# A change to a kernel

A Trainium2 kernel in raw Bass. Each change is traced through the code before it is run; then its result is given, and at the end why.

## The inputs

From the reference program:

~~~python
D_MODEL = 1024
BATCH = 1
SEQ = 512
DEPTH = 1
GRID_W = 64
CTX_LEN = 256
N_FOURIER_GROUPS = 4
FOURIER_GROUP_W = 128
FOURIER_W = N_FOURIER_GROUPS * FOURIER_GROUP_W
N_HEADS = 8
QK_NOPE = 64
QK_ROPE = 32
HEAD_QK = QK_NOPE + QK_ROPE
V_DIM = 64
Q_LORA = 256
KV_LORA = 128
MLA_W = N_HEADS * V_DIM
N_BRANCH = 2
D_FF = 4 * D_MODEL
D_IN = FOURIER_W + Q_LORA + KV_LORA + QK_ROPE + N_BRANCH * D_MODEL
ROPE_THETA = 10000.0
Q_BLOCK = 128
EPS = 1e-6
D_MIX = D_MODEL
D_CONV = D_MIX // 2
D_MLSTM = D_MIX - D_CONV
N_HEADS_2 = 4
HEAD_DIM = D_MLSTM // N_HEADS_2
CONV_WIDTH = 31
QK_CONV_WIDTH = 4
CHUNK = 128
N_GROUPS = 4
EXPERTS_PER_GROUP = 8
N_EXPERTS = N_GROUPS * EXPERTS_PER_GROUP
TOP_K = 2
D_EXPERT = D_MODEL // 2
MOE_BLOCK = 256
F_BIAS_LO = 3.0
F_BIAS_HI = 6.0
D_IN_2 = 2 * D_CONV + 4 * D_MLSTM + 2 * N_HEADS_2
_drawn_inputs = setup_inputs
def setup_inputs(seed=0):
    out = dict(first_inputs(seed))
    for name, value in second_inputs(seed + 1).items():
        if name != "x":
            out[name + "_2"] = value
    return out
def setup_inputs(seed=0):
    import zlib
    import numpy as np
    out = dict(_drawn_inputs(seed))
    spreads = {}
    factors = {'ctx': 3.928,
     'norm1_g': 4.459,
     'b_gate': 8.0,
     'q_norm_g': 8.0,
     'kv_norm_g': 8.0,
     'q_gain': 8.0,
     'k_gain': 8.0,
     'conv_b_2': 3.221,
     'conv_ln_g_2': 4.904,
     'conv_ln_b_2': 4.77,
     'qk_conv_b_2': 5.825,
     'mlstm_norm_g_2': 3.062,
     'norm_ffn_g_2': 2.908,
     'router_group_b_2': 8.0,
     'router_expert_b_2': 5.622,
     'final_norm_g_2': 2.806}
    for name, (base, spread) in spreads.items():
        noise = np.random.default_rng([zlib.crc32(name.encode()), seed]).standard_normal(out[name].shape)
        drawn = base * np.exp(spread * noise) if base else spread * noise
        out[name] = __import__('jax').numpy.asarray(drawn.astype(out[name].dtype))
    for name, factor in factors.items():
        out[name] = (out[name] * factor).astype(out[name].dtype)
    return out
~~~

## The kernel

This version passes the check below. Parts that the changes do not touch are left out, as marked.

~~~python
from contextlib import ExitStack
import concourse.bass as bass
from concourse import mybir
import numpy as np
F32 = mybir.dt.float32
FR = mybir.dt.float32r
BF = mybir.dt.bfloat16
I32 = mybir.dt.int32
U32 = mybir.dt.uint32
ALU = mybir.AluOpType
ACT = mybir.ActivationFunctionType
AX = mybir.AxisListType
P = 128
T = 512
TC = 256
D = 1024
DK = 8
EPS = 1e-6
NEXP = 32
# ... lines 20 to 23 left out
def rope_tables():
    rows = T // 64
    row = np.repeat(np.arange(rows, dtype=np.float32), 64)
    col = np.tile(np.arange(64, dtype=np.float32), rows)
# ... lines 28 to 40 left out
def constants():
# ... lines 42 to 57 left out
    ch = 2 * np.pi * ((i[:, None] * i[None, :]) % P) / P
# ... lines 59 to 76 left out
    at, n = {}, 0
    for name, w in VECTORS:
        at[name] = n
        n += w
    return at, n
def unit_table():
    units, at = [], {}
# ... lines 84 to 87 left out
        for half in range(2):
            put(("mod", j), "ada_w", 4 * half, 4 * half + 4, 512 * j, 512 * j + 512)
    def wide(key, w, k0, k1, n0, n1, step=256):
# ... lines 91 to 106 left out
    for ch in range(4):
# ... lines 108 to 120 left out
class Book:
# ... lines 122 to 127 left out
    def up(self, name, by, key):
# ... lines 129 to 134 left out
        assert self.real or key not in self.value, key
        assert not self.real or self.value[key] == (name, n), (key, name, n)
        self.value[key] = (name, n)
    def also(self, name, key):
        self.name(key, name, self.count[name])
    def done(self, *key):
        if key == (None,):
            return None, 0
        if not self.real:
            return None, 0
        name, n = self.value[key]
        return self.sem(name), n
class Engine:
    def __init__(self, book, name, e):
        self.book, self.name, self.e, self.s, self.seen = book, name, e, name, {}
    def stage(self, name):
        self.s = f"{self.name}_{name}"
    def inc(self, *key, on=None):
        return self.book.up(f"{self.name}_{on}" if on else self.s, 1, (self.name,) + key if key else None)
    def also(self, *key):
        self.book.also(self.s, (self.name,) + key)
    def own(self):
        n = self.book.count.get(self.s, 0)
        return (self.book.sem(self.s), n) if self.book.real and n else (None, 0)
    def land(self, sem, *key):
        return self.book.up("dma_" + sem, 16, ("dma",) + (key or (sem,)))
    def wait_ge(self, sem, value):
        if sem is not None and value > 0 and self.seen.get(id(sem), 0) < value:
            self.e.wait_ge(sem, value)
            self.seen[id(sem)] = value
class Bank:
    def __init__(self, i, t, before):
        self.i, self.t, self.before = i, t, before
# ... lines 168 to 172 left out
        self.at = {}
        self.freed, self.held, self.turn = [(None,)] * len(self.tiles), set(), 0
    def take(self, key, freed, hold=False):
        while self.turn in self.held:
            self.turn = (self.turn + 1) % len(self.tiles)
        i = self.turn
        self.turn = (i + 1) % len(self.tiles)
        assert key not in self.at, key
        b = Bank(i, self.tiles[i], self.freed[i])
        self.freed[i] = freed
        if hold:
            self.held.add(i)
        self.at[key] = b
        return b
# ... lines 187 to 194 left out
def build(nc, A, out, ctx):
    def sb(name, shape, dt=F32):
        return ctx.enter_context(nc.sbuf_tensor(name, shape, dt))
    book = Book(lambda name: ctx.enter_context(nc.semaphore(name)))
    done = book.done
# ... lines 200 to 203 left out
    def at(name, off, shape, dt=F32):
        made[name] = made.get(name, 0) + 1
        t = nc.alloc_sbuf_tensor_at(f"{name}{made[name]}", [P] + list(shape), dt, offset=base0 + 4 * off, align_bytes=4)
        return t[tuple(slice(None) for _ in range(len(shape) + 1))]
    O_HH, O_CST, O_SCR, O_RST, O_RAW, O_HL, PH = 4096, 12288, 13648, 14672, 15184, 21328, 33616
# ... lines 209 to 236 left out
    sqs = sb("sqs", [P, 512])
    nst = sb("nst", [P, 4, 4])
    dmax, vsum = sb("dmax", [P, 16]), sb("vsum", [P, 16])
    scr = at("scr", O_SCR, [2, 512])
    rst = at("rst", O_RST, [512])
    mod_sum = {j: (sqs, rst)[j % 2] for j in range(4, 12)}
    xT = at("xT", 0, [DK, T])
    hH, hL = at("hH", O_HH, [DK, T], FR), at("hL", O_HH + 4096, [DK, T], FR)
    hd_ = nc.dram_tensor("h_scratch", [T, D], F32, kind="Internal").ap()
    od = nc.dram_tensor("sum_scratch", [T, D], F32, kind="Internal").ap()
    ps = Banks([ctx.enter_context(nc.psum_tensor(f"ps{i}", [P, 512], F32)) for i in range(8)])
    def col(name, i=0):
        return vec[:, columns[name] + i:columns[name] + i + 1]
# ... lines 250 to 259 left out
    half_ring = [Place(O_HL + 4096 * i) for i in range(3)]
    units = []
    FIRST_RAW = {3: PH + 4096, 4: PH + 12192, 5: PH + 10144, 9: PH + 8192}
    FIRST_HALF = {8: (PH, PH + 2048), 9: (PH + 4096, PH + 15520)}
    def stream(view, k, n, split=True):
        u = Unit()
        u.n, u.view, u.split = len(units), view, split
        w = k * n
        if u.n in FIRST_RAW:
            r = Place(FIRST_RAW[u.n])
        else:
            r = raw_ring.pop(0)
            raw_ring.append(r)
        u.place = r.off
# ... lines 274 to 279 stand in the diff
                h = Place(hi)
            else:
# ... lines 282 to 295 stand in the diff
                half_ring.append(half_ring.pop(0))
        if i == order["wo"][0]:
            FIRST_RAW[i], FIRST_RAW[i + 1], FIRST_RAW[i + 2] = O_HH, O_HH + 2048, O_RST
            while half_ring[0].off != O_HL:
                half_ring.append(half_ring.pop(0))
# ... lines 301 to 311 stand in the diff
        k, n = (2, 1024) if what == "d" else (4, 512)
        return [stream(A["experts"][x, 2 * "gud".index(what) + h], k, n) for h in range(2)]
    half_ring.append(Place(third.off))
    U_E = {("g", 0): expert_units("g", 0)}
    raw_ring.append(Place(PH + 6144))
    half_ring.append(Place(PH + 12288))
    U_E["u", 0] = expert_units("u", 0)
    for x in range(1, NEXP):
        if x == 2:
            raw_ring.append(Place(PH + 8192))
# ... lines 322 to 346 left out
    QH = [at("QH", o, [512], FR) for o in (O_HH + 7680, PH + 15872)]
    QL = [at("QL", o, [512], FR) for o in (PH + 15360, O_HL + 11264)]
    ropet = at("ropet", PH + 5632, [4, 64])
    kt, qt = at("kt", O_HL, [6, 768]), at("qt", O_HL + 4608, [4, 768])
    KH = [at("KH", O_HL + 8192 + 768 * i, [768], FR) for i in range(2)]
    KL = [at("KL", O_HL + 9728 + 768 * i, [768], FR) for i in range(2)]
    krr, Gb = at("krr", O_HL + 7680, [6, 32]), at("Gb", PH + 5888, [2, 32])
    mxs = at("mxs", O_HL + 11904, [2, 2, 4])
# ... lines 355 to 362 stand in the diff
    wif = at("wif", PH + 16528, [8, 8])
    sg = acc
    lsq = [scr[:, 0, :], scr[:, 1, :], at("lsq", O_HL + 8192, [512]), at("lsq", O_HL + 8704, [512])]
    MIXED = 20
    COMING = (4, 5, 0, 1, 2, 3, 6, 7)
    diag = [C("dftc")[:, 0:128], C("dftc")[:, 128:256]]
    brow = rowbuf[0:1, :]
    g5 = at("g5", O_HL + 8192, [5, 512])
# ... lines 371 to 400 left out
    p12, q12, b12, u12 = keep[:, 8:16], tmp("q12", 8), tmp("b12", 8), tmp("u12", 8)
# ... lines 402 to 420 left out
    Y, Ysq = at("Y", O_HL, [4, 1024]), at("Ysq", O_HL + 4096, [4, 1024])
    SC = float(96) ** -0.5
    so = {n: ctx.enter_context(nc.semaphore("o_" + n)) for n in ("ld", "xg", "pe", "act", "dve", "st", "sl", "tab", "step", "one", "made")}
    def tri(w, x):
        return [(w[0], x[0]), (w[0], x[1]), (w[1], x[0])]
    def wx(u, m0, mw, hi, lo, n0=0, n1=T, nk=8):
# ... lines 427 to 430 left out
    def hs(h):
        return slice(256 * h, 256 * h + 256)
# ... lines 433 to 448 left out
    NORMS = {0: (8, 512, oneD, 0), 1: (8, 256, oneD, 1), 2: (2, 512, oneQ, 0), 3: (1, 512, oneK, 0),
             4: (1, 256, oneK, 0), 5: (8, 512, oneD, 0), 6: (8, 512, oneD, 0), 11: (4, 512, one5, 0),
             12: (8, 512, oneD, 0)}
    SPREADS = [0, 1, 2, 3, 4, 5, 6, "h0", 11, "h2"]
    SPREADS2 = ["h1", "h3"]
    HOLD = {U_WO[0]: "prepared", U_F[0]: None, U_CG[1]: None}
    def pe_program(p):
# ... lines 456 to 485 left out
        def sums(n, d):
            nd, width, one, _ = NORMS[n]
# ... lines 488 to 496 left out
        def spread(s, width, freed, hold=False):
# ... lines 498 to 502 left out
        def total(n):
# ... lines 504 to 509 left out
            last = width // 128 - 1
# ... lines 511 to 606 left out
        def first(k):
# ... lines 608 to 643 left out
        for key, mw, m0 in (("kv", 128, 0), ("kr", 32, 128)):
# ... lines 645 to 684 left out
        for half, n in enumerate(U_WF):
# ... lines 686 to 781 left out
        def scores(h):
            r = h % 2
            p.wait_ge(*done("act", "shift", h))
# ... lines 785 to 817 left out
        for half, n in enumerate(U_WO):
# ... lines 819 to 828 left out
        def project(name, ns, hi, lo, ready, norm=None):
            by_k(name, ns[0:1], (0, 1), hi, lo, 8, ready, "dve")
            p.also("use", ns[0])
            for c, n in enumerate(ns):
                u = units[n]
                if c == 0:
                    continue
                if norm and c == 3:
                    last_two(name, n, hi, lo, norm)
                    continue
                p.wait_ge(*done("dve", "lo", n))
                for m in (2 * c, 2 * c + 1):
                    b = ps.take((name, m), ("dve", name, m))
                    p.wait_ge(*done(*b.before))
                    mm(e, b.t[:, :], wx(u, (m % 2) * 128, 128, hi, lo), p.inc(name, m))
# ... lines 844 to 849 stand in the diff
                bs = [ps.take(("up", 0, m), ("dve", "u2", 0, m)) for m in range(4)]
                for n in ns:
                    p.wait_ge(*done("dve", "lo", n))
                for b in bs:
                    p.wait_ge(*done(*b.before))
                first_by_halves([(b, ("up", 0, m), 128, lambda k, u=units[ns[m // 2]], m0=(m % 2) * 128:
                                  (u.hi[:, k, m0:m0 + 128], u.lo[:, k, m0:m0 + 128])) for m, b in enumerate(bs)], 5)
                for n in ns:
                    p.also("use", n)
# ... lines 859 to 864 stand in the diff
                    m = 2 * c + mi
                    b = ps.take(("up", ch, m), ("dve", "u2", ch, m))
# ... lines 867 to 874 stand in the diff
        u = units[U_CG[0]]
        first = [(("ig",), 36, lambda k: (wifH[:, k, :], wifL[:, k, :]), ("act", "lf0"))]
        first += [(("cg", m), 128, lambda k, m=m: (u.hi[:, k, 128 * m:128 * m + 128], u.lo[:, k, 128 * m:128 * m + 128]),
                   ("act", "cg", m)) for m in range(2)]
        bs = [ps.take(key, freed) for key, _, _, freed in first]
# ... lines 880 to 883 left out
        first_by_halves([(b, key, mw, w) for b, (key, mw, w, _) in zip(bs, first)], 6)
        p.also("use", U_CG[0])
        def product(name, n, m, by):
            u = units[n]
            b = ps.take((name, m), (by, name, m))
            p.wait_ge(*done("dve", "lo", n))
            p.wait_ge(*done(*b.before))
            mm(e, b.t[:, :], wx(u, (m % 2) * 128, 128, hH, hL), p.inc(name, m))
            if m % 2:
                p.also("use", n)
        for name, ns, by in (("cg", U_CG, "act"), ("ca", U_CA, "dve"), ("qk", U_QK, "act")):
# ... lines 895 to 910 left out
        def convolve(n):
            for _ in range(n):
# ... lines 913 to 918 left out
                e.matmul(b.t[:, :], diag[j % 2], up[:, 3, j:j + 512], start=(j == MIXED), stop=(j == 30)).then_inc(
# ... lines 920 to 922 left out
        def value(c, i):
            u = units[U_V[c]]
            b = ps.take(("vN", c, i), ("act", "vN", c, i))
            p.wait_ge(*done("dma", "br"))
# ... lines 927 to 1142 left out
        def turn_x(x):
            for q in range(2):
                b = ps.take(("x4", x, q), ("dve", "xL", x, q))
                p.wait_ge(*done("dma", "xg", x))
# ... lines 1147 to 1213 left out
    def act_program(p):
        e = p.e
        ahead, at_ = 2, [0]
        def convert(n):
            u = units[n]
            at_[0] = n + 1
# ... lines 1220 to 1227 stand in the diff
                for key in AFTER[n]:
                    p.wait_ge(*done(*key))
            e.activation(u.hi, u.raw, ACT.Copy).then_inc(*p.inc("hi", n, on="hi"))
        def use(n):
            while at_[0] <= min(n + ahead, len(units) - 1) and not (at_[0] in HOLD and at_[0] > n):
                convert(at_[0])
        def row(j):
# ... lines 1235 to 1237 left out
            if j != MODS[0]:
                p.wait_ge(*done("pe", "modT", MODS[MODS.index(j) - 1]))
            e.activation(rowbuf[:, :], ps["mod", j].t[0:4, :], ACT.Copy).then_inc(*p.inc("row", j))
        def square(n, d, src, *before):
            p.wait_ge(*done(*before) if d < 2 else done("pe", "sum", n, d - 2))
            e.activation(scr[:, d % 2, 0:NORMS[n][1]], src, ACT.Square).then_inc(*p.inc("sq", n, d))
        def root(n):
            nd, width, _, place = NORMS[n]
# ... lines 1246 to 1249 left out
        def square_next(n, d, src, *before):
            p.wait_ge(*done("dve", "sqa", n, d - 2) if d > 2 else done(*before))
            e.activation(scr[:, d % 2, :] if d else sqs[:, :], src, ACT.Square).then_inc(*p.inc("sq", n, d))
        def root_next(n):
            e.activation(warm[:, :], eps[:, :], ACT.Sqrt).then_inc(*p.inc("warm", n))
        def squares(n, src):
            width = NORMS[n][1]
            for d in range(8):
                if d == 0:
                    p.wait_ge(*done("pe", "sum", 0, 7) if n else (None, 0))
                else:
                    p.wait_ge(*done("dve", "sqa", n, d - 2) if d > 2 else done("dve", "nl", 0, 8 - d) if n else (None, 0))
                e.activation(scr[:, d % 2, 0:width] if d else sqs[:, 0:width], src(d), ACT.Square).then_inc(*p.inc("sq", n, d))
        def rounded(n, ds, width, shift, hi):
            for d in ds:
                p.wait_ge(*done("dve", "ns", n, d))
                if shift:
                    e.activation(hi(d), scr[:, d % 2, 0:width], ACT.Identity, bias=shift(d)).then_inc(*p.inc("nh", n, d))
                else:
                    e.activation(hi(d), scr[:, d % 2, 0:width], ACT.Copy).then_inc(*p.inc("nh", n, d))
        def copy(out_, in_, by):
            e.activation(out_, in_, ACT.Copy).then_inc(*by)
        p.stage("start")
        e.dma_start(vec[:, :], A["vec"]).then_inc(*p.land("vec"))
        e.dma_start(cst, A["cst"]).then_inc(*p.land("cst"))
        p.wait_ge(*done("dma", "vec"))
        e.activation(sil[:, :], cols("c", 16), ACT.Sigmoid).then_inc(*p.inc("sig"))
        convert(0)
        p.wait_ge(*done("pool", "one"))
# ... lines 1279 to 1288 left out
        p.wait_ge(*done("dma", "x"))
# ... lines 1290 to 1351 left out
        for half, n in enumerate(U_WF):
# ... lines 1353 to 1411 left out
        def prepare(h):
# ... lines 1413 to 1415 left out
            for j0, w in ((0, 512), (4, 256)):
                p.wait_ge(*done("pe", "kh", h, j0))
                e.activation(KH[r][0:96, j0 * 128:j0 * 128 + w], ps["kh", h, j0].t[0:96, 0:w], ACT.Copy,
                             scale=col("k_gain")[0:96]).then_inc(*p.inc("khh", h, j0))
            p.wait_ge(*done("pe", "qh", h))
            e.activation(QH[r][0:96, :], ps["qh", h].t[0:96, :], ACT.Copy, scale=col("q_gain")[0:96]).then_inc(
                *p.inc("qhh", h))
        def shift(h):
            p.wait_ge(*done("pe", "mT", h))
            e.activation(QH[h % 2][96:97, :], ps["mT", h].t[0:1, :], ACT.Copy, scale=-1.0).then_inc(*p.inc("shift", h))
        def exponents(h):
            if h > 1:
                p.wait_ge(*done("pe", "v", h - 2))
            for j in range(6):
                p.wait_ge(*done("pe", "st", h, j))
                e.activation(PT[h % 2][:, j, :], ps["st", h, j].t[:, :], ACT.Exp, scale=SC).then_inc(*p.inc("e", h, j))
# ... lines 1432 to 1448 left out
        for half, n in enumerate(U_WO):
# ... lines 1450 to 1453 left out
        def project_normed(name, ns, norm, before, shift):
# ... lines 1455 to 1461 left out
            def square_half(m, h):
                p.wait_ge(*done("dve", name, m, *part(h)))
                p.wait_ge(*done("dve", "sqa", norm, m - 2))
                e.activation(scr[:, m % 2, hs(h)], xT[:, m, hs(h)], ACT.Square).then_inc(*p.inc("sq", norm, m, *part(h)))
# ... lines 1466 to 1469 left out
            def rounded_half(ds, h):
                for d in ds:
                    p.wait_ge(*done("dve", "ns", norm, d, *part(h)))
                    if shift:
                        e.activation(hH[:, d, hs(h)], scr[:, d % 2, hs(h)], ACT.Identity, bias=shift(d)).then_inc(
                            *p.inc("nh", norm, d, *part(h)))
                    else:
                        e.activation(hH[:, d, hs(h)], scr[:, d % 2, hs(h)], ACT.Copy).then_inc(
# ... lines 1478 to 1489 left out
        project_normed("out", U_OUT, 5, lambda m: ("dve", "mrg", 6 + m), lambda d: modc[:, 24 + d, 0:1])
        p.stage("mlp")
        p.wait_ge(*done("pool", "z32"))
        e.activation(wifs[:, :, :], z32[:, 0:8].unsqueeze(2).broadcast_to([P, 8, 40]), ACT.Copy).then_inc(*p.inc("wif0"))
        p.wait_ge(*done("dma", "wif"))
# ... lines 1495 to 1518 stand in the diff
        p.stage("mix")
        ahead = 1
        use(U_CG[1])
        b = ps["ig",]
        p.wait_ge(*done("pe", "ig"))
        e.activation(ig, b.t[0:4, :], ACT.Identity, bias=col("b_i")[0:4]).then_inc(*p.inc("ig"))
        e.activation(lf, b.t[32:36, :], ACT.Identity, bias=col("b_f")[0:4]).then_inc(*p.inc("lf0"))
# ... lines 1526 to 1529 left out
        e.activation(t0_, t0_, ACT.Exp, scale=-1.0).then_inc(*p.inc("t0", 1))
# ... lines 1531 to 1543 left out
        e.activation(em, em, ACT.Exp, scale=-1.0).then_inc(*p.inc("em"))
        use(U_CA[1])
        def gated(m):
            p.wait_ge(*done("dve", "cv", m))
            p.wait_ge(*done("dve", "qkc", m - 2) if m > 1 else done("dve", "nl", 6, 6 + m))
# ... lines 1549 to 1566 left out
        def keys(h):
            p.wait_ge(*done("pe", "kT", h))
            p.wait_ge(*done("dve", "cols"))
            for c in range(3):
                ins = e.activation(kw[h][:, c, :], ps["kT", h].t[:, c * 128:(c + 1) * 128], ACT.Copy,
                                   scale=wcol[:, c, h:h + 1])
# ... lines 1573 to 1576 left out
        def centred(h):
            p.wait_ge(*done("pe", "zc", h))
            e.activation(z[h], ps["zc", h].t[:, :], ACT.Square).then_inc(*p.inc("zs", h))
# ... lines 1580 to 1711 left out
        def gated(x):
# ... lines 1713 to 1716 left out
            for q in range(2):
                e.activation(yb[x % 3][:, q * 512:(q + 1) * 512], ps["ed", x, q].t[:, :], ACT.Copy,
                             scale=gsl[:, x:x + 1]).then_inc(*p.inc("y", x, q))
# ... lines 1720 to 1757 left out
    def dve_program(p):
        e = p.e
        ahead, at_ = 2, [0]
        def convert(n):
            u = units[n]
            at_[0] = n + 1
            if not u.split:
                return
            p.wait_ge(*done("act", "hi", n))
            e.tensor_tensor(u.lo, u.raw, u.hi.bitcast(F32), ALU.subtract).then_inc(*p.inc("lo", n, on="lo"))
        def use(n):
            while at_[0] <= min(n + ahead, len(units) - 1) and not (at_[0] in HOLD and at_[0] > n):
                convert(at_[0])
# ... lines 1771 to 1807 left out
        def spread(s, col_, nt):
            own, dst = (SPREADS2, sqs) if s in SPREADS2 else (SPREADS, rst)
# ... lines 1810 to 1818 left out
        def inverse(n):
            _, width, _, place = NORMS[n]
# ... lines 1821 to 1832 left out
        def normed(n, src, gain, shift, hi, lo, before, d0=0, d1=8):
            nd, width, _, _ = NORMS[n]
# ... lines 1835 to 1852 left out
        def plain(n, src, dst, gain):
            nd, width, _, _ = NORMS[n]
# ... lines 1855 to 1858 left out
        def copy(out_, in_, by):
            e.tensor_copy(out_, in_).then_inc(*by)
        def TT(out_, a, b, op, *key):
            e.tensor_tensor(out_, a, b, op).then_inc(*p.inc(*key))
        def TS(out_, a, s1, s2, op0, op1=None, key=()):
# ... lines 1864 to 1877 left out
        def scale(o):
# ... lines 1879 to 2003 left out
        for n, (project, _, i) in enumerate(todo):
# ... lines 2005 to 2063 left out
        for half, n in enumerate(U_WO):
# ... lines 2065 to 2081 left out
        def last_two(name, n, scale, before, norm, gain, shift):
# ... lines 2083 to 2092 left out
            def inverse_half(h):
# ... lines 2094 to 2097 left out
                p.wait_ge(*done("pe", "spread", SPREADS[SPREADS.index(norm) - 1]))
                e.tensor_tensor(rst[:, hs(h)].rearrange("p (i c) -> p i c", i=2), ident.unsqueeze(1).broadcast_to([P, 2, 128]),
                                c.unsqueeze(2).broadcast_to([P, 2, 128]), ALU.mult).then_inc(*p.inc("spr", norm, *part(h)))
            def scaled(d, h):
# ... lines 2102 to 2106 left out
                else:
                    p.wait_ge(*done("dve", "nl", norm, d - 2, *part(h)))
# ... lines 2109 to 2111 left out
            def lower_half(d, h):
                p.wait_ge(*done("act", "nh", norm, d, *part(h)))
                if shift:
                    e.scalar_tensor_tensor(out=hL[:, d, hs(h)], in0=scr[:, d % 2, hs(h)], scalar=shift(d),
                                           in1=hH[:, d, hs(h)].bitcast(F32), op0=ALU.add, op1=ALU.subtract).then_inc(
                        *p.inc("nl", norm, d, *part(h)))
                else:
                    e.tensor_tensor(hL[:, d, hs(h)], scr[:, d % 2, hs(h)], hH[:, d, hs(h)].bitcast(F32), ALU.subtract).then_inc(
# ... lines 2120 to 2139 left out
                scaled(d, 0)
                lower_half(d - 1, 0)
            lower_half(7, 0)
            for d in range(8):
                scaled(d, 1)
# ... lines 2145 to 2156 stand in the diff
                        add_square(norm, m - 1)
                    p.wait_ge(*done("pe", name, m))
                    if before:
                        p.wait_ge(*done("dve", before, m))
                    if scale:
                        e.scalar_tensor_tensor(out=xT[:, m, :], in0=b.t[:, :], scalar=scale(m), in1=xT[:, m, :],
# ... lines 2163 to 2168 stand in the diff
        for q in range(2):
# ... lines 2170 to 2187 stand in the diff
        use(U_CG[1])
        p.wait_ge(*done("act", "t0", 2))
        e.scalar_tensor_tensor(out=lf, in0=lf, scalar=0.0, in1=t0_, op0=ALU.min, op1=ALU.subtract).then_inc(*p.inc("lf"))
        p.wait_ge(*done("dve", "lf"))
        p.wait_ge(*done("pool", "z4"))
# ... lines 2193 to 2196 left out
        TT(aa, ig, bc, ALU.subtract, "aa")
        for c in range(4):
            sl = slice(c * 128, (c + 1) * 128)
            l = c * 128 + 127
            p.wait_ge(*p.own())
# ... lines 2202 to 2209 left out
        def convolve(n):
            for _ in range(n):
                m, j = next(taps)
                wc = col("conv_w_2", j * 4 + m)
                if j == 0 and m < 3:
                    p.wait_ge(*done("dve", "ca", m))
                    e.tensor_scalar(acc[:, m, :], up[:, m, 0:512], wc, col("conv_b_2", m), ALU.mult, ALU.add).then_inc(
# ... lines 2217 to 2235 left out
        for c, n in enumerate(U_QK):
            use(n)
            convolve(2 if c else 3)
            for m in (2 * c, 2 * c + 1):
# ... lines 2240 to 2242 left out
                for j in range(1, 4):
                    p.wait_ge(*p.own())
# ... lines 2245 to 2529 left out
        p.wait_ge(*done("dma", "fg"))
        for i in range(4):
            f = fs[:, 4 + i:5 + i]
            p.wait_ge(*done("act", "frt", i))
            e.reciprocal(f, f).then_inc(*p.inc("f2", i))
            p.wait_ge(*done("dve", "f2", i))
            e.scalar_tensor_tensor(out=Y[:, i, :], in0=Y[:, i, :], scalar=f, in1=fgb, op0=ALU.mult, op1=ALU.mult).then_inc(
                *p.inc("res", i))
    def pool_program(p):
# ... lines 2539 to 2542 left out
        ins.then_inc(*p.inc("one"))
# ... lines 2544 to 2547 left out
        def k_scale(i):
            p.wait_ge(*done("dve", "krc", i))
            p.wait_ge(*done("dve", "krr", 2))
            e.tensor_tensor(heads(kt[:, i, :], 8)[:, :, 64:96], krr[:, i:i + 1, :].broadcast_to([P, 8, 32]),
                            ssk[:, i, :].unsqueeze(2).broadcast_to([P, 8, 32]), ALU.mult).then_inc(*p.inc("kr", i))
        def q_scale(i):
# ... lines 2554 to 2556 left out
            p.wait_ge(*done("dma", "Gb"))
            e.tensor_tensor(g, qv[:, :, 64:96], Gb[:, 0:1, :].broadcast_to([P, 8, 32]), ALU.mult).then_inc(*p.inc("qg", i))
            p.wait_ge(*done("pool", "qg", i))
            p.wait_ge(*done("dma", "rope"))
            e.tensor_tensor(qv[:, :, 64:96], g, ropet[:, i:i + 1, 0:32].broadcast_to([P, 8, 32]), ALU.mult).then_inc(
                *p.inc("qc", i))
            sn = ropet[:, i:i + 1, 32:64].rearrange("p t (a s j) -> p t a s j", a=2, s=2)
            for s_ in range(2):
                e.tensor_tensor(swapped(m_, s_), swapped(g, 1 - s_), sn[:, :, :, s_, :].broadcast_to([P, 8, 2, 8]),
                                ALU.mult).then_inc(*p.inc("qm", i, s_))
            p.wait_ge(*done("pool", "qm", i, 1))
            e.tensor_tensor(qv[:, :, 64:96], qv[:, :, 64:96], m_, ALU.add).then_inc(*p.inc("qr", i))
        p.wait_ge(*done("dve", "use", U_MOD[11][1]))
        e.memset(V[:, :, :, 1, :], 1.0).then_inc(*p.inc("V"))
        for i in range(4):
# ... lines 2572 to 2577 stand in the diff
        e.memset(qkp[:, :, 0:3], 0.0).then_inc(*p.inc("z2"))
        p.wait_ge(*done("pe", "mlp"))
        for j in range(MIXED, 31):
            if j > MIXED + 1:
                p.wait_ge(*done("pe", "conv", j - 2))
            e.tensor_scalar(diag[j % 2], ident, col("conv_w_2", j * 4 + 3), None, ALU.mult).then_inc(*p.inc("diag", j))
        p.stage("route")
        p.wait_ge(*done("pe", "var", 3))
        e.tensor_copy(triB, C("tri")).then_inc(*p.inc("tri"))
        e.tensor_copy(oneB, one1[:, :]).then_inc(*p.inc("bf"))
        p.stage("moe")
        def gather(x):
# ... lines 2590 to 2592 left out
            else:
# ... lines 2594 to 2597 left out
                p.wait_ge(*done("dma", "hd", 3))
# ... lines 2599 to 2603 left out
        for x in range(NEXP):
# ... lines 2605 to 2607 left out
            p.wait_ge(*(done("dma", "yb", x - 1) if x else done("dma", "od")))
# ... lines 2609 to 2614 left out
    def sp_program(p):
        e = p.e
        p.stage("start")
        def load(n):
# ... lines 2619 to 2625 left out
            if n == U_E["g", 1][1]:
                p.wait_ge(*done("dma", "xg", 0))
            if n == FIFTH:
                p.wait_ge(*done("dve", "tab", 1))
            if n == U_E["d", 0][0]:
                p.wait_ge(*done("dma", "od"))
# ... lines 2632 to 2638 left out
            e.dma_start(u.flat, u.view).then_inc(*p.land("raw%d" % u.place, "u", n))
        for n in range(4):
            load(n)
        e.dma_start(xT, A["x"]).then_inc(*p.land("x"))
        for n in range(4, 10):
            load(n)
        e.dma_start(ctxT, A["ctx"]).then_inc(*p.land("c"))
# ... lines 2646 to 2652 left out
        for i in range(4):
            p.wait_ge(*done("dve", "res", i))
            e.dma_start(out[0, i * 128:(i + 1) * 128, :], Y[:, i, :]).then_inc(*p.land("out", "out", i))
# ... lines 2656 to 2669 left out
    def overflow(p, body, first):
        e = p.e
        if book.real:
            n = e.value_load(ovi[0:1, 8:9], min_val=0, max_val=NOV)
            def blocks(j):
# ... lines 2675 to 2739 left out
    def o_act(e, j):
# ... lines 2741 to 2749 left out
        for q in range(2):
            e.activation(OYB[:, q * 512:(q + 1) * 512], banks[5 + q][:, :], ACT.Copy,
                         scale=gsl[:, NEXP + j:NEXP + j + 1]).then_inc(o, 1)
    def o_lists(e):
# ... lines 2754 to 2757 left out
        def ready():
            e.wait_ge(so["step"], made[0])
        def tt(out_, a, b, op):
            then(e.tensor_tensor(out_, a, b, op))
        def ts(out_, a, s1, s2, op0, op1=None):
# ... lines 2763 to 2846 left out
    block = ctx.enter_context(nc.Block())
    @block.tensor
    def _(e):
        pe_program(Engine(book, "pe", e))
    @block.scalar
    def _(e):
        act_program(Engine(book, "act", e))
    @block.vector
    def _(e):
        dve_program(Engine(book, "dve", e))
    @block.gpsimd
    def _(e):
        pool_program(Engine(book, "pool", e))
    @block.sync
    def _(e):
# ... lines 2862 to 2867 left out
def kernel(**inputs):
# ... lines 2869 to 2881 left out
    units, _ = unit_table()
    streamed = np.zeros((len(units), P, 2048), np.float32)
    for i, (name, k0, k1, n0, n1) in enumerate(units):
# ... lines 2885 to 2897 left out
    for name, n in VECTORS:
# ... lines 2899 to 2902 left out
        elif name in ("b_i", "b_f"):
            c0 = 3072 if name == "b_i" else 3076
# ... lines 2905 to 2923 left out
~~~

## The check

Each version is built for the chip and then run in the instruction-level simulator with its race detector on. The run must end, and the outputs must be finite and agree with the reference within bounds. A version can fail by a data race, a semaphore race, a deadlock, NaN or inf, wrong values, a read of memory that it has not written, or a refusal by the build. The simulator fills memory that was never written with NaN and refuses most reads of bytes that still belong to an earlier tile. The race detector takes semaphore waits and drains, with what follows from them, as order. Queue order serves between TensorE's matmuls and transposes, except in the row-tile case below; on another engine it does not order a compute instruction's write after an earlier compute instruction's read, whatever the distance. It also counts as data races, when nothing orders them, two engines on one PSUM bank and 32-partition quadrant, reads included; two matmuls from different row tiles of one tiling mode into one bank and quadrant; and two Pool instructions in which different Q7 cores both read or both write the same 16 partitions, the cores being counted from each operand's start partition. A wait on an engine's compute instruction covers its earlier compute instructions. Most reads of SBUF or PSUM bytes last written under another tensor's name are refused, padding included.

## Change 1, to the kernel above

~~~diff
--- before.py
+++ after.py
@@ -274,6 +274,7 @@
         u.flat = at("raw", r.off, [2048])[:, 0:w]
         u.raw = u.flat.rearrange("p (k n) -> p k n", k=k)
         u.raw_before, r.last = r.last, u
+        u.blocks, u.half_keys = None, []
         if split:
             if u.n in FIRST_HALF:
                 hi, lo = FIRST_HALF[u.n]
@@ -282,14 +283,20 @@
                 h = half_ring.pop(0)
                 half_ring.append(h)
                 hi, lo = h.off, h.off + 2048
+            u.half_off = hi
             u.hi = at("whi", hi, [w], FR).rearrange("p (k n) -> p k n", k=k)
             u.lo = at("wlo", lo, [w], FR).rearrange("p (k n) -> p k n", k=k)
-            u.half_before, h.last = h.last, u
+            u.half_keys = [("pe", "use", h.last.n)] if h.last else []
+            h.last = u
         units.append(u)
         return u.n
+    BLOCKS = ("a11", "s2", "s1", "s3", "a12", "a22", "s4")
+    block_user = {}
     table, order = unit_table()
     unsplit = [n for j in range(4, 12) for n in order["mod", j]]
     third = half_ring[2]
+    WINOGRAD = {n: ch for ch in range(1, 4) for n in order["up", ch]}
+    BEHIND = {n for ch in range(1, 4) for n in order["dn", ch]}
     for i, (name, k0, k1, n0, n1) in enumerate(table):
         if i == order["g"][0]:
             while half_ring[0].off != O_HL + 4096:
@@ -301,11 +308,36 @@
         if i == order["cg"][0]:
             half_ring.remove(third)
         w = (k1 - k0) * (n1 - n0)
+        if i in WINOGRAD:
+            u = units[stream(A["streamed"][i, :, 0:w], k1 - k0, n1 - n0, False)]
+            c = order["up", WINOGRAD[i]].index(i)
+            if i == order["up", 1][0]:
+                block_user.update({(h.off - O_HL) // 1024 + j: ("pe", "use", h.last.n) for h in half_ring for j in range(4)})
+            first = (half_ring[0].off - O_HL) // 1024 + 7 * c
+            u.split, u.blocks = True, []
+            for j in range(7):
+                b = (first + j) % 12
+                hi = at("bhi", O_HL + 1024 * b, [4, 128], FR)
+                u.blocks.append((hi, at("blo", O_HL + 1024 * b + 512, [4, 128], FR), block_user[b]))
+                block_user[b] = ("pe", "block", i, j)
+            if c == 3:
+                half_ring.append(half_ring.pop(0))
+            continue
         stream(A["streamed"][i, :, 0:w], k1 - k0, n1 - n0, name != "dfts" and i not in unsplit)
+        if i in BEHIND:
+            b0 = (units[i].half_off - O_HL) // 1024
+            units[i].half_keys = sorted({block_user[b0 + j] for j in range(4)})
+            block_user.update({b0 + j: ("pe", "use", i) for j in range(4)})
     U_MOD = {j: order["mod", j] for j in range(12)}
     U_Q, U_KV, U_F, U_DFT, U_WF = order["q"][0], order["kv"][0], order["f"], order["dft"], order["wf"]
     U_G, U_WO, U_OUT = order["g"], order["wo"], order["out"]
     U_UP, U_DN = [order["up", ch] for ch in range(4)], [order["dn", ch] for ch in range(4)]
+    STEPS = [(n, None, 4 * c + 3) for c, n in enumerate(U_DN[0])]
+    STEP_AT = {n: 4 * c for c, n in enumerate(U_DN[0])}
+    for ch in range(1, 4):
+        for n in U_UP[ch] + U_DN[ch]:
+            STEP_AT[n] = STEPS[-1][2] + 1
+            STEPS += [(n, j, STEP_AT[n] + j) for j in range(7)] if n in WINOGRAD else [(n, None, STEP_AT[n] + 3)]
     U_QK, U_CG, U_CA, U_V, U_O, U_OUT2 = (order[n] for n in ("qk", "cg", "ca", "v", "o", "out2"))
     MODS = MOD_FIRST
     def expert_units(what, x):
@@ -355,8 +387,19 @@
     ssk, ssq = at("ssk", O_HL + 7936, [6, 8]), at("ssq", O_HL + 7984, [4, 8])
     krss = at("krss", O_HL + 8016, [6])
     wkvb = at("wkvb", PH + 15232, [1024])
-    UH = [at("UH", PH + 8192 * i, [8, 512], FR) for i in range(2)]
-    UL = [at("UL", PH + 8192 * i + 4096, [8, 512], FR) for i in range(2)]
+    UH, UL = at("UH", PH, [8, 512], FR), at("UL", PH + 4096, [8, 512], FR)
+    TH = [at("TH", PH + 8192 + 2048 * i, [4, 256], FR) for i in range(4)]
+    TL = [at("TL", PH + 9216 + 2048 * i, [4, 256], FR) for i in range(4)]
+    freed = [at("freed", O_HH + 4096 * i, [DK, T])[:, 0:4, 256:512] for i in (1, 0)]
+    tsum = [freed[0], freed[1], freed[0], freed[1]]
+    S1, S2, S3, S4 = (freed[i // 2][:, :, 128 * (i % 2):128 * (i % 2) + 128] for i in range(4))
+    p1s, u2s, w34 = rst[:, 0:256], rst[:, 256:512], sqs.rearrange("p (i t) -> p i t", i=2)
+    quad = scr.rearrange("p m t -> p (m t)")
+    def block_source(n, j):
+        r = units[n].raw
+        return (r[:, 0:4, 0:128], S2, S1, S3, r[:, 4:8, 0:128], r[:, 4:8, 128:256], S4)[j]
+    def block_low(n, j):
+        return ("dve", "lo", n) if j == 6 else ("dve", "low", n, j)
     up, acc = at("up", PH, [4, 542]), at("acc", PH + 2168, [4, 512])
     qkp, qkc = at("qkp", PH + 4216, [8, 515]), at("qkc", PH + 8336, [8, 512])
     vN, og = at("vN", PH + 12432, [4, 512]), at("og", PH + 14480, [4, 512])
@@ -844,6 +887,35 @@
                 p.also("use", n)
         project("out", U_OUT, hH, hL, lambda k: ("dve", "mrg", k), 5)
         p.stage("mlp")
+        def seven(ch, c, n):
+            a = ps.take(("a", ch, c), ("dve", "u2s", ch, c))
+            b = ps.take(("b", ch, c), ("dve", "c22", ch, c))
+            d = ps.take(("d", ch, c), ("dve", "c11", ch, c))
+            f = ps.take(("f", ch, c), ("dve", "c1221", ch, c))
+            b11, b21, b22 = ((hH[:, a:a + 4, t:t + 256], hL[:, a:a + 4, t:t + 256]) for a, t in ((0, 0), (4, 0), (4, 256)))
+            t1, t2, t3, t4 = ((TH[i], TL[i]) for i in range(4))
+            def product(j, bank, half, right):
+                hi, lo, _ = units[n].blocks[j]
+                p.wait_ge(*done(*block_low(n, j)))
+                for k in range(4):
+                    for i, (l, r) in enumerate(tri((hi[:, k, :], lo[:, k, :]), (right[0][:, k, :], right[1][:, k, :]))):
+                        ins = e.matmul(bank.t[:, hs(half)], l, r, start=(k == 0 and i == 0), stop=(k == 3 and i == 2))
+                ins.then_inc(*p.inc("block", n, j))
+            p.wait_ge(*done(*a.before))
+            product(0, a, 0, b11)
+            p.wait_ge(*done("dve", "tl", 1))
+            product(1, a, 1, t2)
+            p.wait_ge(*done(*b.before))
+            product(2, b, 0, t1)
+            p.wait_ge(*done("dve", "tl", 2))
+            product(3, b, 1, t3)
+            p.wait_ge(*done(*d.before))
+            product(4, d, 0, b21)
+            p.wait_ge(*done("dve", "tl", 3))
+            p.wait_ge(*done(*f.before))
+            product(5, f, 1, t4)
+            product(6, f, 0, b22)
+            p.also("use", n)
         for ch in range(4):
             if ch == 0:
                 ns = U_UP[0][0:2]
@@ -859,6 +931,9 @@
             for c, n in enumerate(U_UP[ch]):
                 if ch == 0 and c < 2:
                     continue
+                if n in WINOGRAD:
+                    seven(ch, c, n)
+                    continue
                 u = units[n]
                 p.wait_ge(*done("dve", "lo", n))
                 for mi in range(2):
@@ -867,8 +942,7 @@
                     p.wait_ge(*done(*b.before))
                     mm(e, b.t[:, :], wx(u, mi * 128, 128, hH, hL), p.inc("up", ch, m))
                 p.also("use", n)
-            project("dn%d" % ch, U_DN[ch], UH[ch % 2], UL[ch % 2], lambda k: ("dve", "ul", ch, k),
-                    6 if ch == 3 else None)
+            project("dn%d" % ch, U_DN[ch], UH, UL, lambda k: ("dve", "ul", ch, k), 6 if ch == 3 else None)
             p.also("chunk", ch)
         p.also("mlp")
         p.stage("mix")
@@ -1220,8 +1294,8 @@
             if not u.split:
                 return
             p.wait_ge(*done("dma", "u", n))
-            if u.half_before:
-                p.wait_ge(*done("pe", "use", u.half_before.n))
+            for key in u.half_keys:
+                p.wait_ge(*done(*key))
             if HOLD.get(n):
                 p.wait_ge(*done("pe", HOLD[n]))
             if n in AFTER:
@@ -1495,24 +1569,54 @@
         p.wait_ge(*done("act", "wif0"))
         for q in range(2):
             copy(wifH[:, :, 32 * q:32 * q + 4], wif[:, :, 4 * q:4 * q + 4], p.inc("wif", q))
+        step = [0]
+        def ready(last):
+            while step[0] < len(STEPS) and STEPS[step[0]][2] <= last:
+                n, j, _ = STEPS[step[0]]
+                step[0] += 1
+                if j is None:
+                    if n >= at_[0]:
+                        convert(n)
+                    continue
+                at_[0] = n + 1
+                hi, _, before = units[n].blocks[j]
+                p.wait_ge(*(done("pool", BLOCKS[j], n) if j in (1, 2, 3, 6) else done("dma", "u", n)))
+                p.wait_ge(*done(*before))
+                copy(hi, block_source(n, j), p.inc("high", n, j))
+        def seven(ch, c, n):
+            g = STEP_AT[n]
+            p.wait_ge(*done("pe", "block", n, 1))
+            if n != U_UP[1][0]:
+                p.wait_ge(*done("dve", "c11", *((ch, c - 1) if c else (ch - 1, 3))))
+            copy(p1s, ps["a", ch, c].t[:, 0:256], p.inc("p1s", ch, c))
+            for j in range(6):
+                ready(g + j + 11)
+            p.wait_ge(*done("dve", "c1221", ch, c))
+            e.activation(quad, quad, ACT.Relu).then_inc(*p.inc("r", ch, c))
+            p.wait_ge(*done("act", "r", ch, c))
+            p.wait_ge(*done("pe", "chunk", ch - 1))
+            e.activation(UH[:, 2 * c:2 * c + 2, :], scr[:, :, :], ACT.Square).then_inc(*p.inc("uh2", ch, c))
+            e.activation(quad, quad, ACT.Square).then_inc(*p.inc("us", ch, c))
+            ready(g + 17)
         for ch in range(4):
-            q = ch % 2
             for c, n in enumerate(U_UP[ch]):
+                if n in WINOGRAD:
+                    seven(ch, c, n)
+                    continue
                 use(n)
                 for m in (2 * c, 2 * c + 1):
                     p.wait_ge(*done("pe", "up", ch, m))
-                    if m > 1:
-                        p.wait_ge(*done("dve", "ul", ch, m - 2))
-                    else:
-                        p.wait_ge(*done("dve", "ul", ch - 1, 6 + m) if ch else done("dve", "nl", 5, 6 + m))
+                    p.wait_ge(*done("dve", "ul", ch, m - 2) if m > 1 else done("dve", "nl", 5, 6 + m))
                     e.activation(scr[:, m % 2, :], ps["up", ch, m].t[:, :], ACT.Relu).then_inc(*p.inc("u1", ch, m))
                     p.wait_ge(*done("dve", "u2", ch, m))
-                    if ch > 1:
-                        p.wait_ge(*done("pe", "chunk", ch - 2))
-                    copy(UH[q][:, m, :], scr[:, m % 2, :], p.inc("uh", ch, m))
+                    copy(UH[:, m, :], scr[:, m % 2, :], p.inc("uh", ch, m))
             if ch < 3:
-                for n in U_DN[ch]:
-                    use(n)
+                for c, n in enumerate(U_DN[ch]):
+                    ready(STEP_AT[n] + 11)
+                    if ch == 0 and c < 2:
+                        for i in (2 * c, 2 * c + 1):
+                            p.wait_ge(*done("pool", "t", i))
+                            copy(TH[i], tsum[i], p.inc("th", i))
             else:
                 project_normed("dn3", U_DN[3], 6, lambda m: ("dve", "ul", 3, 6 + m), None)
         convert(U_CG[1])
@@ -2145,12 +2249,12 @@
                 if d:
                     lower_half(d - 1, 1)
             lower_half(7, 1)
-        def project(name, ns, scale, before, norm=None, gain=None, shift=None):
+        def project(name, ns, scale, before, norm=None, gain=None, shift=None, coming=None, behind=None):
             for c, n in enumerate(ns):
                 if norm and c == 3:
                     last_two(name, n, scale, before, norm, gain, shift)
                     continue
-                use(n)
+                (coming or use)(n)
                 for m in (2 * c, 2 * c + 1):
                     b = ps[name, m]
                     if norm and m > 1:
@@ -2163,6 +2267,8 @@
                                                op0=ALU.mult, op1=ALU.add).then_inc(*p.inc(name, m))
                     else:
                         TT(xT[:, m, :], xT[:, m, :], b.t[:, :], ALU.add, name, m)
+                if behind:
+                    behind(c)
         project("out", U_OUT, lambda m: modc[:, 16 + m, 0:1], None, 5, lambda d: A2[:, d:d + 1],
                 lambda d: modc[:, 24 + d, 0:1])
         p.stage("mlp")
@@ -2170,18 +2276,72 @@
             p.wait_ge(*done("act", "wif", q))
             TT(wifL[:, :, 32 * q:32 * q + 4], wif[:, :, 4 * q:4 * q + 4], wifH[:, :, 32 * q:32 * q + 4].bitcast(F32),
                ALU.subtract, "wif", q)
+        step = [0]
+        def ready(last):
+            while step[0] < len(STEPS) and STEPS[step[0]][2] <= last:
+                n, j, _ = STEPS[step[0]]
+                step[0] += 1
+                if j is None:
+                    if n >= at_[0]:
+                        convert(n)
+                    continue
+                at_[0] = n + 1
+                hi, lo, _ = units[n].blocks[j]
+                p.wait_ge(*done("act", "high", n, j))
+                TT(lo, block_source(n, j), hi.bitcast(F32), ALU.subtract, *block_low(n, j)[1:])
+        def lower_up(ch, m):
+            p.wait_ge(*done("act", "uh", ch, m))
+            TT(UL[:, m, :], scr[:, m % 2, :], UH[:, m, :].bitcast(F32), ALU.subtract, "ul", ch, m)
+        def lower_pair(ch, c):
+            p.wait_ge(*done("act", "us", ch, c))
+            e.tensor_tensor(UL[:, 2 * c:2 * c + 2, :], scr[:, :, :], UH[:, 2 * c:2 * c + 2, :].bitcast(F32),
+                            ALU.subtract).then_inc(*p.inc("ul", ch, 2 * c))
+            p.also("ul", ch, 2 * c + 1)
+        def seven(ch, c, n):
+            g = STEP_AT[n]
+            a, b, d, f = (ps[x, ch, c].t for x in "abdf")
+            ready(g + 11)
+            p.wait_ge(*done("pe", "block", n, 1))
+            p.wait_ge(*done("act", "p1s", ch, c))
+            TT(u2s, a[:, 256:512], p1s, ALU.add, "u2s", ch, c)
+            ready(g + 12)
+            if c:
+                lower_pair(ch, c - 1)
+            p.wait_ge(*done("pe", "block", n, 3))
+            p.wait_ge(*done("dve", "u2s", ch, c))
+            e.tensor_tensor(w34, b[:, :].rearrange("p (i t) -> p i t", i=2), u2s.unsqueeze(1).broadcast_to([P, 2, 256]),
+                            ALU.add).then_inc(*p.inc("w34", ch, c))
+            ready(g + 13)
+            p.wait_ge(*done("dve", "w34", ch, c))
+            TT(quad[:, 768:1024], b[:, 0:256], w34[:, 1, :], ALU.add, "c22", ch, c)
+            ready(g + 14)
+            p.wait_ge(*done("pe", "block", n, 4))
+            TT(quad[:, 0:256], d[:, 0:256], p1s, ALU.add, "c11", ch, c)
+            ready(g + 15)
+            ready(g + 16)
+            p.wait_ge(*done("pe", "block", n, 6))
+            TT(quad[:, 256:768], f[:, :], sqs[:, :], ALU.add, "c1221", ch, c)
+            ready(g + 17)
+            if c == 3:
+                lower_pair(ch, c)
+        def lower_sum(i):
+            p.wait_ge(*done("act", "th", i))
+            TT(TL[i], tsum[i], TH[i].bitcast(F32), ALU.subtract, "tl", i)
         for ch in range(4):
-            q = ch % 2
             for c, n in enumerate(U_UP[ch]):
+                if n in WINOGRAD:
+                    seven(ch, c, n)
+                    continue
                 use(n)
                 for m in (2 * c, 2 * c + 1):
                     r = m % 2
                     p.wait_ge(*done("act", "u1", ch, m))
                     TT(scr[:, r, :], ps["up", ch, m].t[:, :], scr[:, r, :], ALU.mult, "u2", ch, m)
-                    p.wait_ge(*done("act", "uh", ch, m))
-                    TT(UL[q][:, m, :], scr[:, r, :], UH[q][:, m, :].bitcast(F32), ALU.subtract, "ul", ch, m)
+                    lower_up(ch, m)
             project("dn%d" % ch, U_DN[ch], lambda m: modc[:, 40 + m, 0:1], "dn%d" % (ch - 1) if ch else None,
-                    6 if ch == 3 else None, lambda d: col("norm_mix_g_2", d))
+                    6 if ch == 3 else None, lambda d: col("norm_mix_g_2", d),
+                    coming=(lambda n: ready(STEP_AT[n] + 11)) if ch < 3 else None,
+                    behind=(lambda c: c < 2 and [lower_sum(i) for i in (2 * c, 2 * c + 1)]) if ch == 0 else None)
         convert(U_CG[1])
         p.stage("mix")
         ahead = 1
@@ -2572,6 +2732,37 @@
             q_scale(i)
         for i in range(6):
             k_scale(i)
+        p.stage("mlp")
+        h11, h12, h21, h22 = ([v.bitcast(F32) for v in (hH[:, a:a + 4, t:t + 256], hL[:, a:a + 4, t:t + 256])]
+                              for a, t in ((0, 0), (0, 256), (4, 0), (4, 256)))
+        f1, f2 = freed
+        def sub(out_, a, b, op, *key):
+            p.wait_ge(*p.own())
+            e.tensor_tensor(out_, a, b, op).then_inc(*p.inc(*key))
+        p.wait_ge(*done("pe", "up", 0, 7))
+        sub(f1, h12[0], h12[1], ALU.add, "b12")
+        sub(f1, f1, h11[0], ALU.subtract, "t1")
+        sub(f1, f1, h11[1], ALU.subtract, "t", 0)
+        sub(f2, h22[0], f1, ALU.subtract, "t2")
+        sub(f2, f2, h22[1], ALU.add, "t", 1)
+        p.wait_ge(*done("dve", "tl", 0))
+        sub(f1, f2, h11[0], ALU.subtract, "t3")
+        sub(f1, f1, h11[1], ALU.subtract, "t", 2)
+        p.wait_ge(*done("dve", "tl", 1))
+        sub(f2, h21[0], f2, ALU.subtract, "t4")
+        sub(f2, f2, h21[1], ALU.add, "t", 3)
+        p.wait_ge(*done("dve", "tl", 3))
+        last = None
+        for n in WINOGRAD:
+            r = units[n].raw
+            a11, a12, a21, a22 = r[:, 0:4, 0:128], r[:, 4:8, 0:128], r[:, 0:4, 128:256], r[:, 4:8, 128:256]
+            p.wait_ge(*done("dma", "u", n))
+            for name, out_, a, b, op in (("s1", S1, a21, a22, ALU.add), ("s2", S2, S1, a11, ALU.subtract),
+                                         ("s3", S3, a11, a21, ALU.subtract), ("s4", S4, a12, S2, ALU.subtract)):
+                if last:
+                    p.wait_ge(*done(*block_low(last, BLOCKS.index(name))))
+                sub(out_, a, b, op, name, n)
+            last = n
         p.stage("mix")
         p.wait_ge(*done("pe", "mlp"))
         e.memset(up[:, :, 0:30], 0.0).then_inc(*p.inc("z1"))
~~~

### Trace

1. The hunks in order.
- `stream`: `half_before` becomes the list `half_keys`; `half_off` and `blocks` are added.
- Streaming loop: up units of chunks 1 to 3 lose their half slots. Each gets 7 blocks of 1024 floats out of 12 at `O_HL`; the dn units behind them take `half_keys` from `block_user`.
- `STEPS`, `STEP_AT`: conversion positions.
- Buffers: one `UH`/`UL` at PH, `TH`/`TL` from PH+8192, `freed` over a quarter of hH and a quarter of hL, and views of `rst`, `sqs`, `scr`.
- PE `seven`: banks a, b, d, f.
- ACT: `half_keys`, `ready`, `seven`, the `TH` copies.
- DVE: `coming` and `behind`, `ready`, `seven`, `lower_pair`, `lower_sum`.
- Pool: T sums, then S sums for each unit.

2. Is the algebra right? With C = Wᵀh, A21 = `r[:, 0:4, 128:256]` and A12 = `r[:, 4:8, 0:128]`. Pool forms T1 = B12−B11, T2 = B22−T1, T3 = T2−B11 = B22−B12, and the last sum is B21−T2. Bank a holds P1 | S2·T2, b holds S1·T1 | S3·T3, d holds A12·B21, f holds S4·B22 | A22·(B21−T2). `u2s` = U2 and `w34` = U4 | U3. C22 = b[0:256]+U3, C11 = d+P1, and f+`sqs` gives C12 | C21. `quad` is then C11, C12, C21, C22, which is the two rows of `scr`. The values are right.

3. Are the block slots consistent? Four units of 7 blocks are 28, or 4 mod 12, and `if c == 3` turns `half_ring` by one place. The first block of up1 sits where dn0[1] sat, because four dn units cover three places, so `block_user` starts from the proper `h.last`. A dn unit lists the users of all four of its blocks, and sorting tuples of "block" and "use" is legal. ACT waits on `before`; DVE writes `lo` only after `done("act", "high", n, j)`. Closed.

4. Can the conversions deadlock? Up1[0] starts at position 16. The last dn0 trip calls `ready(12 + 11)`, so positions up to 23 are prepared, including all seven blocks 16..22. A unit at g that follows another unit of its chunk finds positions through g+10 prepared by that unit's last `ready`. Inside it, ACT's `ready(g+16)` needs PE position g+4, which PE reaches from blocks already lowered. DVE uses g+11 to g+17 in the same order. For up3[3], g+17 reaches dn3[1] (g+14), and the old `use` takes the rest. No cycle appears.

5. Are the T sums ordered? Pool waits for `up 0 7` before overwriting B12, which later products do not read. `f1` is rewritten after `tl 0` and `f2` after `tl 1`; each `tl` waits on its `th`, so ACT's reads are covered. S1 to S4 start after `tl 3`. DVE emits tl 0 and 1 after trip 0 of dn0, tl 2 and 3 after trip 1; ACT's th 2 needs only tl 0. Every `sub` waits on `p.own()`, which the Trainium skill's GPSIMD page calls for where consecutive Pool instructions depend across cores. Closed.

6. Are the S buffers and raw slots reused safely? For the next unit each S write waits for `block_low(last, BLOCKS.index(name))`, which follows ACT's `high`; Pool's own reads fall under `own()`. `lo` is the last of the seven, after all raw reads. The load's wait lies in omitted lines; `u.split = True` and the key `("dve", "lo", n)` keep the form available to it.

7. Are the banks clean? ACT reads a[0:256] after block 1, when both products in a are complete, and DVE reads a after `p1s`. DVE reads b, d and f after blocks 3, 4 and 6, the last writes to each. Each take is freed by the last DVE reader. This avoids the PSUM collision that the Trainium skill's PSUM page describes by bank and quadrant. Closed.

8. `p1s`, `u2s`, `w34` between units. ACT rewrites `p1s` after `c11` of the previous unit. `u2s` is rewritten after DVE has waited on the previous `w34`. `sqs` is rewritten after the previous `c1221` read it: DVE waits for `p1s`, which ACT issues after its own wait on that `c1221`. Ordered.

9. `scr` on DVE. `lower_pair(ch, c - 1)` reads `scr`; `c22` overwrites part of it. `w34` is issued after `lower_pair`, and `c22` waits on `w34`, so the read is covered. `lower_pair` has itself waited on `us`, the last ACT access. Closed on DVE.

10. `scr` on ACT, inside `seven`. The lines are:
`e.activation(quad, quad, ACT.Relu).then_inc(*p.inc("r", ch, c))`
`p.wait_ge(*done("act", "r", ch, c))`
`p.wait_ge(*done("pe", "chunk", ch - 1))`
`e.activation(UH[:, 2 * c:2 * c + 2, :], scr[:, :, :], ACT.Square).then_inc(*p.inc("uh2", ch, c))`
`e.activation(quad, quad, ACT.Square).then_inc(*p.inc("us", ch, c))`
The wait on `r` orders Relu's write before both squares. The `uh2` instruction then reads all 1024 floats of `scr` in each partition, and `us` writes the same 1024 floats through `quad`, a rearranged view of `scr`. Does anything order that write after that read? No wait stands between the two lines. The value of `uh2` is never waited for before `us`; the wait on `us` in `lower_pair` comes afterwards and only covers both for DVE. The pair is a write after an earlier read on ScalarE, and the check says queue order does not serve there.

11. Could an earlier wait cover it? A wait on `r` precedes `uh2`, and `chunk ch-1` belongs to the previous chunk. Nothing between them comes back from another engine. The old ACT loop avoided this case: it reads `scr` into `UH` and writes that half again only after DVE's `ul` two steps later, which waited on `uh`. The new pair repeats in all 12 units, first at ch 1, c 0.

12. Remaining places. `UH` is written after `chunk ch-1`, so the single buffer is safe against PE. `TH`/`TL` end at PH+16384, below `wif` at PH+16528. `sqs.rearrange` is applied to the tensor itself; the form of that call is documented for tensors, so no refusal follows.

13. The algebra, slots, banks and cross-engine waits hold. The fault is the in-place Square over `scr` directly behind the Square that reads it, with no wait on `uh2`. It lies in the fixed instruction order, so every schedule contains it, and the detector should report it in the first Winograd unit. The forecast is a data race on `scr`.

Verdict before the run: it fails with a data race (chance of passing: 7 in 100).

### Result

The version passed the check. It also gave the right result on a Trainium2 chip.

## Why change 1 passed

A near version read memory that it had not written, or went out of bounds:

~~~text
RuntimeError: Attempt to read data for sbuf tensor freed2_1076 (id: 1070) accessed memory that's potentially conflicting with
  - hH1_53 (line 206, 
~~~

From that version to this one (the hunks that bear on the fault; 4 others are left out):

~~~diff
--- before.py
+++ after.py
@@ -2742,6 +2734,6 @@
             k_scale(i)
         p.stage("mlp")
-        h11, h21, h22 = ([v.bitcast(F32) for v in (hH[:, a:a + 4, t:t + 256], hL[:, a:a + 4, t:t + 256])]
-                         for a, t in ((0, 0), (4, 0), (4, 256)))
+        h11, h12, h21, h22 = ([v.bitcast(F32) for v in (hH[:, a:a + 4, t:t + 256], hL[:, a:a + 4, t:t + 256])]
+                              for a, t in ((0, 0), (0, 256), (4, 0), (4, 256)))
         f1, f2 = freed
         def sub(out_, a, b, op, *key):
@@ -2749,5 +2741,5 @@
             e.tensor_tensor(out_, a, b, op).then_inc(*p.inc(*key))
         p.wait_ge(*done("pe", "up", 0, 7))
-        sub(f1, f2, f1, ALU.add, "b12")
+        sub(f1, h12[0], h12[1], ALU.add, "b12")
         sub(f1, f1, h11[0], ALU.subtract, "t1")
         sub(f1, f1, h11[1], ALU.subtract, "t", 0)
~~~

The place that broke in the near version is the first Pool sum, which reads B12 out of bytes that `freed` also names. `hH` and `hL` were the last names to write them; nothing had yet been written under `freed`. The check's rule decides it: most reads of bytes last written under another tensor's name are refused, and this was one of them.

This version reads `sub(f1, h12[0], h12[1], ALU.add, "b12")`, with `h12` sliced from `hH` and `hL` at rows 0:4, columns 256:512. Its output is the first write under `freed`. `f2` is likewise written by "t2" before any read.

The near version had `sub(f1, f2, f1, ALU.add, "b12")`. `f2` is `freed[1]`, the second one made, at `O_HH`, over `hH`. That matches the message's `freed2_1076` against `hH1_53`. The bytes were the same, so that refusal concerns names; its effect on a chip is not run.

The ACT pair `uh2` then `us` passed with no wait printed between them. `us` reads and rewrites the bytes that `uh2` reads. The Trainium skill calls ScalarE's queue strict FIFO. Which rule of the detector admits the pair is not shown, and the check's sentence on queue order reads otherwise.

The trace in hindsight. Steps 10 and 13 went wrong; the facts in step 11 stand, since no wait covers the pair. Step 10 asked "Does anything order that write after that read?" and took the absence of a wait between `uh2` and `us` as enough for a report. It applied the check's sentence to an in-place pass whose input is exactly the bytes the previous instruction read. The result contradicts that, and no printed line says why, so a chance of passing of 7 in 100 was too low. The passing version still contains the pair. Every schedule does contain it, as step 13 says; what falls is that step's forecast that the detector reports it as a data race on `scr`.

No step asked under which name B12 is read. Step 5 checked the order of the T sums and closed without the ownership of `freed`. The lines `freed = [at("freed", ...` and `h12` taken from `hH` and `hL` show both the risk and its answer: the first operands carry the names that wrote the bytes, and `f1` and `f2` are written before they are read.

To carry over. When a change lays a new tensor name over live data, check that the first reads use the name that wrote the bytes and that the new name is written before it is read. An in-place ScalarE step directly after another read of the same bytes passed here, so a missing wait in that shape alone did not decide a race.
